# SSD branch: turning the x and B blocks token-major through DRAM and 2-byte DMA transposes, with new flip times

A Trainium2 kernel in Tile, reviewed for correctness before it was run.

## The reference

~~~python
import math
import jax, jax.numpy as jnp
from jax import lax
import numpy as np
D_MODEL = 1024
BATCH = 1
SEQ = 512
DEPTH = 1
SSD_EXPAND = 2
D_INNER = SSD_EXPAND * D_MODEL
SSD_HEAD_DIM = 64
SSD_HEADS = D_INNER // SSD_HEAD_DIM
SSD_GROUPS = 8
SSD_STATE = 128
SSD_CONV = 5
SSD_CHUNK = 128
CONV_DIM = D_INNER + 2 * SSD_GROUPS * SSD_STATE
ATTN_HEAD_DIM = 64
ATTN_Q_HEADS = D_MODEL // ATTN_HEAD_DIM
ATTN_KV_HEADS = 4
ATTN_WIDTH = ATTN_Q_HEADS * ATTN_HEAD_DIM
KV_WIDTH = ATTN_KV_HEADS * ATTN_HEAD_DIM
WINDOW = 128
BLOCK = 128
N_BUCKETS = 32
MAX_DISTANCE = 128
D_FF = 4 * D_MODEL
EPS = 1e-6
IN_SPLITS = (D_INNER, CONV_DIM, 2 * SSD_HEADS, ATTN_WIDTH, KV_WIDTH, KV_WIDTH, 2 * D_MODEL)
N_IN = sum(IN_SPLITS)
kernel_name = 'hybrid_ssd_swa_encoder'
def rmsnorm(x, g):
    xf = x.astype(jnp.float32)
    y = xf * lax.rsqrt(jnp.mean(xf * xf, axis=-1, keepdims=True) + EPS)
    return (y * g.astype(jnp.float32)).astype(x.dtype)
def split_cols(t, sizes):
    idx, acc = [], 0
    for s in sizes[:-1]:
        acc += s
        idx.append(acc)
    return jnp.split(t, idx, axis=-1)
def depthwise_conv(u, w, b):
    pad = (SSD_CONV - 1) // 2
    y = lax.conv_general_dilated(u, w.astype(u.dtype), window_strides=(1,), padding=[(pad, pad)],
                                 dimension_numbers=('NWC', 'WIO', 'NWC'),
                                 feature_group_count=u.shape[-1])
    return y + b.astype(u.dtype)
def segsum_exp(a):
    cs = jnp.cumsum(a, axis=-1)
    diff = cs[..., :, None] - cs[..., None, :]
    L = a.shape[-1]
    mask = jnp.tril(jnp.ones((L, L), dtype=bool))
    return jnp.exp(jnp.where(mask, diff, -jnp.inf))
def ssd_scan(x, dt, a, b, c):
    Bsz, S, G, R, P = x.shape
    N = b.shape[-1]
    nc, L = S // SSD_CHUNK, SSD_CHUNK
    x = x.reshape(Bsz, nc, L, G, R, P)
    dt = dt.reshape(Bsz, nc, L, G, R)
    b = b.reshape(Bsz, nc, L, G, N)
    c = c.reshape(Bsz, nc, L, G, N)
    a_dt = jnp.moveaxis(dt * a, 2, -1)
    a_cs = jnp.cumsum(a_dt, axis=-1)
    xdt = x * dt[..., None]
    decay = segsum_exp(a_dt)
    cb = jnp.einsum('bclgn,bcsgn->bcgls', c, b)
    y_diag = jnp.einsum('bcgls,bcgrls,bcsgrp->bclgrp', cb, decay, xdt)
    decay_states = jnp.exp(a_cs[..., -1:] - a_cs)
    states = jnp.einsum('bclgn,bcgrl,bclgrp->bcgrpn', b, decay_states, xdt)
    chunk_decay = jnp.exp(a_cs[..., -1])
    def step(h, inp):
        st, dec = inp
        return h * dec[..., None, None] + st, h
    h0 = jnp.zeros((Bsz, G, R, P, N), x.dtype)
    _, prev = lax.scan(step, h0, (jnp.moveaxis(states, 1, 0), jnp.moveaxis(chunk_decay, 1, 0)))
    prev = jnp.moveaxis(prev, 0, 1)
    y_off = jnp.einsum('bclgn,bcgrpn,bcgrl->bclgrp', c, prev, jnp.exp(a_cs))
    return (y_diag + y_off).reshape(Bsz, S, G, R, P)
def gated_rmsnorm(y, z, w):
    u = y * jax.nn.silu(z.astype(jnp.float32))
    ug = u.reshape(u.shape[:-1] + (SSD_GROUPS, D_INNER // SSD_GROUPS))
    ug = ug * lax.rsqrt(jnp.mean(ug * ug, axis=-1, keepdims=True) + EPS)
    return ug.reshape(u.shape) * w.astype(jnp.float32)
def ssd_branch(z, xbc, dt_raw, conv_w, conv_b, dt_bias, a_log, d_skip, norm_w, w_out):
    Bsz, S = z.shape[:2]
    G, R, P, N = SSD_GROUPS, SSD_HEADS // SSD_GROUPS, SSD_HEAD_DIM, SSD_STATE
    xbc = jax.nn.silu(depthwise_conv(xbc, conv_w, conv_b))
    xs, bs, cs = split_cols(xbc, (D_INNER, G * N, G * N))
    xs = xs.astype(jnp.float32).reshape(Bsz, S, G, R, P)
    bs = bs.astype(jnp.float32).reshape(Bsz, S, G, N)
    cs = cs.astype(jnp.float32).reshape(Bsz, S, G, N)
    dt = jax.nn.softplus(dt_raw.astype(jnp.float32).reshape(Bsz, S, 2, G, R)
                         + dt_bias.astype(jnp.float32).reshape(2, G, R))
    a = -jnp.exp(a_log.astype(jnp.float32)).reshape(2, G, R)
    y_fwd = ssd_scan(xs, dt[:, :, 0], a[0], bs, cs)
    fl = lambda t: jnp.flip(t, axis=1)
    y_bwd = fl(ssd_scan(fl(xs), fl(dt[:, :, 1]), a[1], fl(bs), fl(cs)))
    y = y_fwd + y_bwd + xs * d_skip.astype(jnp.float32).reshape(G, R, 1)
    y = gated_rmsnorm(y.reshape(Bsz, S, D_INNER), z, norm_w)
    return y.astype(z.dtype) @ w_out
def t5_bucket(rel):
    nb = N_BUCKETS // 2
    max_exact = nb // 2
    ret = jnp.where(rel > 0, nb, 0)
    n = jnp.abs(rel)
    nf = jnp.maximum(n, 1).astype(jnp.float32)
    large = max_exact + (jnp.log(nf / max_exact) / math.log(MAX_DISTANCE / max_exact)
                         * (nb - max_exact)).astype(jnp.int32)
    large = jnp.minimum(large, nb - 1)
    return ret + jnp.where(n < max_exact, n, large)
def window_attention(q, k, v, sink, rel_table):
    Bsz, S = q.shape[:2]
    nb = S // BLOCK
    rep = ATTN_Q_HEADS // ATTN_KV_HEADS
    qb = q.reshape(Bsz, nb, BLOCK, ATTN_KV_HEADS, rep, ATTN_HEAD_DIM)
    def band(t):
        t = t.reshape(Bsz, S, ATTN_KV_HEADS, ATTN_HEAD_DIM)
        t = jnp.pad(t, ((0, 0), (BLOCK, BLOCK), (0, 0), (0, 0)))
        t = t.reshape(Bsz, nb + 2, BLOCK, ATTN_KV_HEADS, ATTN_HEAD_DIM)
        return jnp.concatenate([t[:, :-2], t[:, 1:-1], t[:, 2:]], axis=2)
    kb, vb = band(k), band(v)
    logits = jnp.einsum('bnqgrd,bnkgd->bngrqk', qb, kb).astype(jnp.float32) * (ATTN_HEAD_DIM ** -0.5)
    i = jnp.arange(BLOCK)[:, None]
    j = jnp.arange(3 * BLOCK)[None, :]
    rel = j - BLOCK - i
    bias = rel_table[t5_bucket(rel)].astype(jnp.float32)
    bias = jnp.transpose(bias, (2, 0, 1)).reshape(ATTN_KV_HEADS, rep, BLOCK, 3 * BLOCK)
    kpos = jnp.arange(nb)[:, None] * BLOCK + j - BLOCK
    valid = (jnp.abs(rel) <= WINDOW)[None] & ((kpos >= 0) & (kpos < S))[:, None, :]
    logits = jnp.where(valid[None, :, None, None], logits + bias, -jnp.inf)
    sink_l = sink.astype(jnp.float32).reshape(1, 1, ATTN_KV_HEADS, rep, 1, 1)
    m = jnp.maximum(jnp.max(logits, axis=-1, keepdims=True), sink_l)
    p = jnp.exp(logits - m)
    p = p / (jnp.sum(p, axis=-1, keepdims=True) + jnp.exp(sink_l - m))
    out = jnp.einsum('bngrqk,bnkgd->bnqgrd', p.astype(v.dtype), vb)
    return out.reshape(Bsz, S, ATTN_WIDTH)
def setup_inputs(seed: int = 0) -> dict:
    key = jax.random.key(seed)
    ks = jax.random.split(key, 24)
    f32 = jnp.float32
    nrm = lambda k, shape, s: jax.random.normal(k, shape, f32) * s
    gain = lambda k, shape: 1.0 + 0.05 * jax.random.normal(k, shape, f32)
    dt0 = jnp.exp(jax.random.uniform(ks[10], (DEPTH, 2, SSD_HEADS), f32, math.log(1e-3), math.log(1e-1)))
    return {
        'x': jax.random.normal(ks[0], (BATCH, SEQ, D_MODEL), f32),
        'pre_mix_norm': gain(ks[1], (DEPTH, D_MODEL)),
        'w_in': nrm(ks[2], (DEPTH, D_MODEL, N_IN), D_MODEL ** -0.5),
        'b_gate': nrm(ks[3], (DEPTH, 2 * D_MODEL), 0.1),
        'conv_w': nrm(ks[4], (DEPTH, SSD_CONV, 1, CONV_DIM), SSD_CONV ** -0.5),
        'conv_b': nrm(ks[5], (DEPTH, CONV_DIM), 0.02),
        'dt_bias': dt0 + jnp.log(-jnp.expm1(-dt0)),
        'a_log': jnp.log(jax.random.uniform(ks[6], (DEPTH, 2, SSD_HEADS), f32, 1.0, 16.0)),
        'd_skip': gain(ks[7], (DEPTH, SSD_HEADS)),
        'ssd_norm': gain(ks[8], (DEPTH, D_INNER)),
        'w_ssd_out': nrm(ks[9], (DEPTH, D_INNER, D_MODEL), D_INNER ** -0.5),
        'attn_sink': nrm(ks[11], (DEPTH, ATTN_Q_HEADS), 0.5),
        'rel_bias_table': nrm(ks[12], (N_BUCKETS, ATTN_Q_HEADS), 0.5),
        'w_attn_out': nrm(ks[13], (DEPTH, ATTN_WIDTH, D_MODEL), ATTN_WIDTH ** -0.5),
        'w_o': nrm(ks[14], (DEPTH, D_MODEL, D_MODEL), D_MODEL ** -0.5),
        'post_mix_norm': gain(ks[15], (DEPTH, D_MODEL)),
        'pre_mlp_norm': gain(ks[16], (DEPTH, D_MODEL)),
        'w_mlp_in': nrm(ks[17], (DEPTH, D_MODEL, D_FF), D_MODEL ** -0.5),
        'w_mlp_out': nrm(ks[18], (DEPTH, D_FF, D_MODEL), D_FF ** -0.5),
        'post_mlp_norm': gain(ks[19], (DEPTH, D_MODEL)),
    }
def reference(x, pre_mix_norm, w_in, b_gate, conv_w, conv_b, dt_bias, a_log, d_skip, ssd_norm,
              w_ssd_out, attn_sink, rel_bias_table, w_attn_out, w_o, post_mix_norm,
              pre_mlp_norm, w_mlp_in, w_mlp_out, post_mlp_norm):
    for l in range(DEPTH):
        h = rmsnorm(x, pre_mix_norm[l])
        proj = h @ w_in[l]
        z, xbc, dt_raw, q, k, v, gates = split_cols(proj, IN_SPLITS)
        y_ssd = ssd_branch(z, xbc, dt_raw, conv_w[l], conv_b[l], dt_bias[l], a_log[l],
                           d_skip[l], ssd_norm[l], w_ssd_out[l])
        y_attn = window_attention(q, k, v, attn_sink[l], rel_bias_table) @ w_attn_out[l]
        g = jax.nn.sigmoid((gates + b_gate[l]).astype(jnp.float32)).astype(x.dtype)
        g_ssd, g_attn = g[..., :D_MODEL], g[..., D_MODEL:]
        mixed = (g_ssd * y_ssd + g_attn * y_attn) @ w_o[l]
        x = x + rmsnorm(mixed, post_mix_norm[l])
        h = rmsnorm(x, pre_mlp_norm[l])
        f = jnp.square(jax.nn.relu(h @ w_mlp_in[l])) @ w_mlp_out[l]
        x = x + rmsnorm(f, post_mlp_norm[l])
    return x
_drawn_inputs = setup_inputs
def setup_inputs(seed=0):
    import zlib
    import numpy as np
    out = dict(_drawn_inputs(seed))
    spreads = {}
    factors = {'d_skip': 3.011, 'attn_sink': 8.0, 'conv_b': 2.76}
    for name, (base, spread) in spreads.items():
        noise = np.random.default_rng([zlib.crc32(name.encode()), seed]).standard_normal(out[name].shape)
        drawn = base * np.exp(spread * noise) if base else spread * noise
        out[name] = __import__('jax').numpy.asarray(drawn.astype(out[name].dtype))
    for name, factor in factors.items():
        out[name] = (out[name] * factor).astype(out[name].dtype)
    return out
~~~

## The kernel before

This version passed the check below.

Parts that the change does not touch are left out, as marked.

~~~python
import math
from collections import deque
from contextlib import ExitStack
import numpy as np
import concourse.bass as bass
import concourse.tile as tile
from concourse import mybir
F32 = mybir.dt.float32
F32R = mybir.dt.float32r
U16 = mybir.dt.uint16
AF = mybir.ActivationFunctionType
ALU = mybir.AluOpType
AX = mybir.AxisListType
PSUM = bass.MemoryType.PSUM
DRAM = bass.MemoryType.DRAM
S, D = 512, 1024
NT = 4
EPS = 1e-6
NEG = -1.0e30
C_Z, C_X, C_B, C_C, C_DT = 0, 2048, 4096, 5120, 6144
C_Q, C_K, C_V, C_GS, C_GA = 6208, 7232, 7488, 7744, 8768
CHUNKS = (1, 0, 2, 3)
ORDER = "xxBCzz"
SLOTS, RAW, SPL, PP = 83, 3, 3, 3
LO = {n: [[(0, 256), (1, 256)], [(0, 256), (1, 256)]] for n in ("B11", "B21", "B22", "T1", "T2", "T3", "T4")}
LAST_LO = dict(LO, **{n: [LO[n][0], [(0, 512)]] for n in ('T1', 'T2', 'T3', 'T4')})
MIX_ORDER, MOST = (0, 4, 2, 6, 1, 5, 3, 7), 3
MIX_LO = {n: [[(0, 512)], [(0, 512)]] for n in LO}
SPLIT_Y = ((0, 5, 6), (5, 10, 4), (10, 14, 2))
Y_BANK = ["ps"] * 8
YLO = ["pppp"] * 8
MIX_FAR = (2,3,5,6,8,9,11,12)
MIX_LEAD = (('B11', 4), ('B21', 3), ('B22', 2), ('B12', 2))
PP_BANKS = {("o", "Z"), (3, "Z")}
PAIRS = (1, 0), (2, 3)
JOINED = (0, 3, 4, 5, 6, 7)
ALONE = (7,)
HALVES, HALF_PP, FLIP1, HALF_LO = 4, 3, 1, "pppp"
FAR, AHEAD = (2,3,5,6,8,9,11,12,), 5
BACK = 3
IN_BANK = range(8)
END, END_BANK = 256, "ps"
SHARED = ((3, 2, 1), (4, 3, 1))
CLOSING = ("S4", 0), ("S3", 0), ("S4", 1), ("A22", 0), ("S3", 1), ("A22", 1)
PIECES = 3
WARM = 8
V_CHUNKS = ((0, 2), (2, 5), (5, 8))
W_CHUNKS = ((0, 1), (1, 2), (2, 3), (3, 5), (5, 8))
PLAIN, SCALE_AT, RAW_Q = 1, 3.5, 2
COLD = 5000.0
RATE, EARLY, START, LAND, TURN = 260, 370, 20000, 2500, 200
OUTPUT = 350
SCAN = dict(load=1, weigh=(-2, -0.5), states=(0, 1), prep=(0, 1.5, 3, 4.5), outs=(2.5, 5.5), rms=9, finish=12,
            x_flip=2, b_flip=2)
LAST = dict(SCAN, prep=(0, 1, 3, 4), outs=(2.5, 5.5), rms=8, finish=11)
HEADS = dict(scores=0, flip=2, values=3.5)
BUCKET_STARTS = (1, 2, 3, 4, 5, 6, 7, 8, 12, 16, 23, 32, 46, 64, 91)
def buckets():
    rel = np.arange(512) - 255
    bucket = np.searchsorted(np.array(BUCKET_STARTS), np.abs(rel), side="right")
    return np.where(rel > 0, bucket + 16, bucket), np.abs(rel) > 128
def packed(given):
    rows = lambda n: given[n].reshape(-1, 128)
    xt, wv = given["x"][0].T.reshape(8, 128, 512), np.concatenate(
        [given["w_in"][0][:, c:c + n].reshape(8, 128, n) for c, n in ((C_V, 256), (C_DT, 64))], axis=2)
    piece = lambda k0, k1: wv[k0:k1].transpose(1, 0, 2).reshape(128, -1)
    cv = np.concatenate([rows(n) for n in ("conv_w", "conv_b", "b_gate", "ssd_norm", "pre_mlp_norm")]).T
    row = np.concatenate([given[n].reshape(-1) for n in ("dt_bias", "a_log", "attn_sink", "d_skip")])
    bucket, far = buckets()
    bias = np.ascontiguousarray(given["rel_bias_table"][bucket].T)
    bias[:, far] = NEG
    blocks = lambda a: np.ascontiguousarray(a.reshape(-1, 8, 128, a.shape[1] // 128, 128).transpose(3, 0, 2, 1, 4))
    w_in = given["w_in"][0]
    mats = {"w_in": np.concatenate([w_in[:, :C_DT], w_in[:, C_Q:]], axis=1)}
    mats.update({n: given[n][0] for n in ("w_attn_out", "w_ssd_out", "w_mlp_in")})
    first = np.concatenate([rows("pre_mix_norm").T, piece(0, 1)], axis=1)
    wv = np.concatenate([a.reshape(-1) for a in (first, *(piece(*c) for c in W_CHUNKS[1:]))])
    return {**{n + "_b": blocks(a) for n, a in mats.items()}, "cv": np.ascontiguousarray(cv), "row": row, "bias": bias,
            "xt": np.ascontiguousarray(xt), "wv": wv}
class Slots:
    def __init__(self, pool, n, tags):
        self.pool, self.free, self.slot, self.n, self.tags = pool, deque(range(n)), {}, 0, tags
    def get(self, name, shape=(128, 512), dtype=F32):
        s = self.free.popleft()
        self.n += 1
        t = self.pool.tile(list(shape), dtype, tag=f"s{s}", name=f"{name}_{self.n}", bufs=1)
        self.tags[t.tensor.name] = f"s{s}", 1
        self.slot[id(t)] = (s, t)
        return t
    def put(self, *tiles):
        for t in tiles:
            self.free.append(self.slot.pop(id(t))[0])
class Planner:
    HOLD = 4000
    OVERLAP = {"ACT": 95, "DVE": 78, "POOL": 37, "PE": 0, "SP": 0}
    AFTER = {"ACT": 35, "DVE": 34, "POOL": 80, "PE": 53, "SP": 60}
    def __init__(self, instructions, tags):
# ... lines 98 to 102 left out
        self.cost = [self.duration(n) for n in range(len(self.ins))]
        self.kind = [self.matmul_kind(n) if e == "PE" else None for n, e in enumerate(self.eng)]
        self.awaited, n0 = {}, None
        self.runs, last = [], None
        for n, k in enumerate(self.kind):
            if k is None:
                continue
            if k[1] and last == n0:
# ... lines 111 to 113 left out
            n0 = n
            last = n if k[1] else None
        for run in self.runs:
            needed = set().union(*(self.pre[n] for n in run)) - set(run)
# ... lines 118 to 123 left out
    def change(a, b):
        t = 0 if a is None or a[1] == b[1] else 190 if b[1] else 147
        return t + (87 if a is not None and b[0] and not a[0] else 0)
    def next_matmul(self, some, ready, done, t, kind):
        now = sorted(n for n in some if ready[n] <= t)
        now = [n for n in now if all(done[m] <= t for m in self.awaited.get(n, ()))] or now
        first = now[0]
        if kind is None or self.kind[first] == kind:
            return first
        same = [n for n in now if self.kind[n] == kind]
        if not kind[0]:
            other = [n for n in now if not self.kind[n][0]]
            return (same or other or now)[0]
        return same[0] if same and min(ready[n] for n in now if self.kind[n] != kind) > t - self.HOLD else first
    @staticmethod
    def operands(aps):
        return [b for a in aps if (b := getattr(a, "bass_ap", None)) is not None]
    @staticmethod
    def region(ap):
        dims = [list(d) for d in ap.ap]
        step = dims[0][0]
        if step == 0 or ap.tensor.name.startswith(("csT", "csE", "rrow", "srow")):
            lo = ap.offset
            hi = lo + sum(s * (n - 1) for s, n in dims)
# ... lines 148 to 150 left out
        for s, n in dims[1:]:
            at = [a + s * k for a in at for k in range(n)] if s not in (1, -1) or len(at) > 1 else at
            if s in (1, -1) and len(at) == 1 and len(dims) == 2:
                a = at[0] if s == 1 else at[0] - n + 1
# ... lines 155 to 161 left out
    def depend(self):
        self.pre = [set() for _ in self.ins]
        live, users, ring, seen, first, base, after = {}, {}, {}, {}, {}, {}, {}
        self.turn = [set() for _ in self.ins]
        for n, i in enumerate(self.ins):
            for write, aps in ((False, i.ins), (True, i.outs)):
                for ap in self.operands(aps):
# ... lines 169 to 189 left out
                    for u, w, q0, q1, k in live[name]:
                        hit = q0 < p1 and p0 < q1 and k & m
                        if u != n and (hit and (w or write) or psum):
                            self.pre[n].add(u)
                        if not (u != n and (psum or write and hit and p0 <= q0 and q1 <= p1 and k & ~m == 0)):
                            kept.append((u, w, q0, q1, k))
                    if not any(u in self.pre[n] for u, *_ in live[name]):
# ... lines 197 to 202 left out
        self.post, self.next = [[] for _ in self.ins], [[] for _ in self.ins]
        for n, p in enumerate(self.pre):
            p.discard(n)
            self.turn[n] -= p
# ... lines 207 to 211 left out
    def duration(self, n):
# ... lines 213 to 232 left out
        if e == "ACT":
            c = (170 if psum else 205) + 0.82 * w + (175 if len(outs) > 1 else 0)
            return c + (85 if columns else 0) * (w < 512 or columns > 1), False
        if e == "POOL":
            if "pow" in str(getattr(i, "op", "")):
# ... lines 238 to 336 left out
class Quantum:
    def __init__(self, chunks, run, release=None):
        self.chunks, self.run = chunks, run
        self.release = len(chunks) if release is None else release
class Trunk:
    def __init__(self, ctx, tc, ins, out, dbg=None):
# ... lines 343 to 345 left out
        pool = lambda name, **kw: ctx.enter_context(tc.tile_pool(name=name, bufs=1, **kw))
# ... lines 347 to 362 left out
    def bank(self, tag, shape=(128, 512)):
        bufs = {"pp": PP, "ps": 8 - PP}[tag]
        t = self.pm.tile([128, 512], F32, tag=tag, name=self.name(tag), bufs=bufs)
        self.tags[t.tensor.name] = tag, bufs
        return t
    def const(self, name, shape, dtype=F32):
        return self.cp.tile(list(shape), dtype, tag=name, name=name)
    def tmp(self, tag, shape, bufs=2, dtype=F32):
        t = self.cp.tile(list(shape), dtype, tag=tag, name=self.name(tag), bufs=bufs)
# ... lines 372 to 387 left out
    def mm(self, out, lhsT, rhs, start, stop, more=False):
        self.nc.tensor.matmul(out, lhsT, rhs, start=start, stop=stop, skip_group_check=more)
    def tr(self, out, src):
        n = src.shape[0]
        self.nc.tensor.transpose(out, src, self.ident[:n, :n])
    def mm3(self, ps, a, b, first, last, more=False):
        self.mm(ps, a[0], b[0], first, False, more)
        self.mm(ps, a[0], b[1], False, False, more)
        self.mm(ps, a[1], b[0], False, last, more)
    def split(self, hi, lo, src, scale=None):
        nc = self.nc
        if scale is None:
# ... lines 400 to 407 left out
    def at(self, q, fn):
        self.acts.setdefault(max(q, self.now), []).append(fn)
    def later(self, d, fn):
        self.at(self.now + 1 + d, fn)
    def add(self, *quanta):
        self.quanta.extend(quanta)
    def weight_parts(self):
        hi = self.wp.tile([128, 1024], F32R, tag="wh", name=self.name("wh"), bufs=SPL)
        self.tags[hi.tensor.name] = "wh", SPL
        lo = self.wp.tile([128, 1024], F32R, tag="wl", name=self.name("wl"), bufs=SPL)
        self.tags[lo.tensor.name] = "wl", SPL
        return hi, lo
    def chunk_raw(self, i):
# ... lines 421 to 424 left out
        raw = self.wp.tile([128, 1024], F32, tag="wr", name=self.name("wr"), bufs=RAW)
# ... lines 426 to 428 left out
    def chunk_split(self, i):
# ... lines 430 to 435 left out
        hi = self.wp.tile([128, 1024], F32R, tag="wh", name=self.name("wh"), bufs=SPL)
# ... lines 437 to 444 left out
        lo = self.wp.tile([128, 1024], F32R, tag="wl", name=self.name("wl"), bufs=SPL)
# ... lines 446 to 468 left out
    def chain(self):
        plan = Planner(self.nc.cur_bb.bb.instructions, self.tags)
        info = mybir.DependencyInfo(mybir.DependencyClass.NoSync, mybir.DependencyReason.DATA)
        for order in plan.plan().values():
            for a, b in zip(order, order[1:]):
                self.tc.add_manual_dep(plan.ins[b], plan.ins[a].name, info, reason="planned order")
# ... lines 475 to 506 left out
    def v_quanta(self):
# ... lines 508 to 513 left out
        def chunk(k0, k1):
            kk, g = k1 - k0, 8 if k0 == 0 else 0
            raw = []
            def loads():
                r = self.wp.tile([128, 1024], F32, tag="wr", name=self.name("wr"), bufs=RAW)
# ... lines 519 to 597 left out
    def raw_tokens(self):
        nc = self.nc
        for k, x in enumerate(self.xt):
            g = self.gT[:, k:k + 1]
            if k < PLAIN:
                for c in (slice(0, 256), slice(256, 512)):
                    nc.vector.tensor_scalar(self.xg[k][:, c], x[:, c], self.g0 if k == 0 else g, None, op0=ALU.mult)
            hi, lo = self.hr[k]
            for c in (slice(0, 256), slice(256, 512)) if k == 1 else (slice(0, 512),):
                self.split_by(hi[:, c], lo[:, c], x[:, c], g)
        for t in range(4):
# ... lines 609 to 611 left out
    def load_tokens(self, t):
        xs = [self.slots.get("x") for _ in range(2)]
        for j, x in enumerate(xs):
            self.nc.sync.dma_start(x, self.d_x[0, t * 128:(t + 1) * 128, j * 512:(j + 1) * 512])
        return xs
    def token_scale(self, t, xt):
# ... lines 618 to 627 left out
    def scale_tokens(self, ones):
        nc = self.nc
        get, put = self.slots.get, self.slots.put
        rb = self.bank("pp")
        for t in range(4):
            dg = get("dg", (128, 128))
            nc.vector.tensor_scalar(dg, self.ident, self.rst0[:, t:t + 1], None, op0=ALU.mult)
            self.mm(rb[:, t * 128:(t + 1) * 128], ones, dg, True, True)
            put(dg)
        self.rb = get("rb")
        nc.scalar.copy(self.rb, rb)
        for k in range(8):
            x = self.xt[k]
            hi, lo = self.h[k]
            nc.vector.scalar_tensor_tensor(x, x, self.gT[:, k:k + 1], rb, op0=ALU.mult, op1=ALU.mult)
            nc.scalar.copy(hi, x)
            for c in (slice(0, 256), slice(255, 512)):
                nc.gpsimd.tensor_tensor(lo[:, c], x[:, c], hi[:, c].bitcast(F32), op=ALU.subtract)
        put(*self.xt, *self.xg)
    def transpose_split(self, src, name, tag="ps"):
        ps = self.bank(tag)
        for t in range(NT):
            self.tr(ps[:, t * 128:(t + 1) * 128], src(t))
        hi, lo = self.slots.get(name, dtype=F32R), self.slots.get(name, dtype=F32R)
        self.split(hi, lo, ps)
# ... lines 653 to 656 left out
    def scan_constants(self):
# ... lines 658 to 660 left out
        for i in range(2):
            a = slice(i * 64, (i + 1) * 64)
            nc.vector.tensor_copy(self.dcol[a], dsk[a].rearrange("p (b u) -> p b u", u=2)[:, :, i])
        self.ones_r = self.const("ones_r", [128, 128], F32R)
        nc.scalar.copy(self.ones_r, self.ones)
    def norm_rows(self, name):
        g = [self.slots.get(name) for _ in range(2)]
# ... lines 668 to 670 left out
    def vectors(self):
        nc = self.nc
        self.cv = self.const("cv", [128, 232])
        nc.sync.dma_start(self.cv, self.d_cv)
        nc.gpsimd.tensor_scalar(self.cv[:, :224], self.cv[:, :224], 0.5, None, op0=ALU.mult)
        self.wtap = lambda t, b: self.cv[:, t * 32 + b:t * 32 + b + 1]
        self.cbias = lambda b: self.cv[:, 160 + b:161 + b]
# ... lines 678 to 680 left out
    def dt_math(self):
# ... lines 682 to 688 left out
        v, r, p, al = w
        bank = self.bank("ps")
        e, s2 = (bank[:, a:a + 256].rearrange("p (c h) -> p c h", c=4) for a in (0, 256))
        nc.scalar.activation(r, v, AF.Abs)
        nc.scalar.activation(e, r, AF.Exp, scale=-1.0)
# ... lines 694 to 706 left out
        def sums():
            pc = self.bank("ps")
            pc3 = pc[:, :256].rearrange("p (c h) -> p c h", c=4)
            self.mm(pc3[:, :, 0:32], self.U, al[:, :, 0:32], True, True)
            self.mm(pc3[:, :, 32:64], self.L, al[:, :, 32:64], True, True)
            pt = self.bank("ps")
            self.mm(pt[:, :256], self.ones, al, True, True)
            nc.vector.tensor_copy(self.cs, pc3)
            nc.scalar.activation(self.ncs, self.cs, AF.Copy, scale=-1.0)
            pt3 = pt[:, :256].rearrange("p (c h) -> p c h", c=4)
            nc.scalar.activation(self.dec, pt3, AF.Exp)
            nc.vector.tensor_tensor(self.coef, pt3, self.cs, op=ALU.subtract)
# ... lines 719 to 721 left out
        def rows():
            px = self.bank("ps")
            for c in range(4):
                self.tr(px[:64, c * 128:(c + 1) * 128], self.cs[:, c, :])
            csr, cse = get("csr"), get("cse")
            nc.vector.tensor_copy(csr[:64], px[:64])
            nc.scalar.activation(cse[:64], px[:64], AF.Exp)
            self.csT = self.dp.tile([64, 512], F32, name="csT")
            self.csE = self.dp.tile([64, 512], F32, name="csE")
            chunks = lambda a: a.rearrange("p (c t) -> p c t", c=4)
            nc.sync.dma_start(self.inside(self.csT, 0, [128, 64], [8192, 4], [1, 128]), chunks(csr[:64]))
            for i in range(2):
                nc.sync.dma_start(self.inside(self.csE, 4096 * i, [128, 32], [8192, 4], [1, 128]), chunks(cse[i:64:2]))
            put(csr, cse)
            self.show("dt", self.dt)
            self.show("cs", self.cs)
        self.later(4, sums)
        self.later(5, rows)
    def kv_quanta(self):
        nc = self.nc
        get = self.slots.get
        self.KH, self.KL = [], []
        def k_done(ps):
            nc.vector.tensor_tensor(ps, ps, self.rb, op=ALU.mult)
            H, L = ([get(n, dtype=F32R) for _ in range(2)] for n in ("KH", "KL"))
            a, b = slice(0, 64), slice(64, 128)
            nc.scalar.copy(H[0], ps)
            nc.vector.tensor_tensor(L[0], ps, H[0].bitcast(F32), op=ALU.subtract)
            for c in (b, a):
                nc.scalar.copy(H[1][c], ps[b])
                nc.scalar.copy(L[1][c], L[0][b])
            nc.scalar.copy(H[0][b], ps[a])
            nc.scalar.copy(L[0][b], L[0][a])
            self.KH += H
            self.KL += L
        hh = lambda: self.hr
        return [self.cm(self.d_w_in_b, C_K - 64 + 128 * i, hh, k_done) for i in range(2)]
    def backward(self, ap):
        return ap.rearrange("p (n t) -> p n t", t=128)[:, :, ::-1]
    def q_quantum(self, i):
        nc = self.nc
        blocks = lambda ap: ap.rearrange("p (n t) -> p n t", t=128)
        raw = i < RAW_Q
        def done(ps):
            if raw:
                nc.vector.scalar_tensor_tensor(ps, ps, 0.125, self.rb, op0=ALU.mult, op1=ALU.mult)
            for u in range(2):
                a = slice(u * 64, u * 64 + 64)
                b = slice(64 - u * 64, 128 - u * 64)
                q = self.slots.get("Q", dtype=F32R)
                if raw:
                    self.Q[2 * i + u] = q
                    back = self.backward(ps[a])
                    nc.scalar.copy(blocks(q[a]), back)
                    nc.vector.tensor_tensor(blocks(q[b]), back, blocks(q[a]).bitcast(F32), op=ALU.subtract)
                    continue
                self.Q[2 * i + u] = q
                back = self.backward(ps[a])
                nc.scalar.activation(blocks(q[a]), back, AF.Copy, scale=0.125)
                nc.vector.scalar_tensor_tensor(blocks(q[b]), back, 0.125, blocks(q[a]).bitcast(F32), op0=ALU.mult, op1=ALU.subtract)
            if i == RAW_Q - 1:
                self.slots.put(self.rb, *sum(self.hr, ()))
        return self.cm(self.d_w_in_b, C_Q - 64 + 128 * i, lambda: self.hr if raw else self.h, done)
    def attn_bias(self, h):
        bt = self.bt[h] = self.slots.get("bt", (128, 384))
        base = self.d_bias[h:h + 1]
        self.nc.sync.dma_start(bt, bass.AP(tensor=base.tensor, offset=base.offset, ap=[[1, 128], [1, 384]]))
    @staticmethod
    def halves(t, *dims):
        return t.bitcast(U16)[:, :2 * t.shape[-1]] if not dims else t.bitcast(U16)[:, :math.prod(dims)].rearrange(
            "p (b r) -> p b r", b=dims[0])
    def turned(self, src, w, land):
        nc = self.nc
        d = self.slots.get("dp")
        apart = d.bitcast(U16)[:, :2 * w]
        nc.vector.tensor_copy(apart.rearrange("p (u k) -> p u k", u=2),
                              src.bitcast(U16)[:, :2 * w].rearrange("p (k u) -> p u k", u=2))
        z = self.dp.tile([128, 2 * w], U16, name=self.name("zt"))
        nc.sync.dma_start(z, apart)
        self.slots.put(d)
        land(z.rearrange("p (u k) -> (p u) k", u=2))
    def attn_scores(self, h):
        nc = self.nc
        q, j = self.Q.pop(h), h // 4
        bt = self.bt.pop(h)
        mx, sm, es = (self.tmp(n, [128, 4], 4) for n in ("mx", "sm", "es"))
        P, own = [], []
        for n in range(4):
            j0, j1 = (128 if n == 0 else 0), (256 if n == 3 else 384)
            k0, w = n * 128 - 128 + j0, j1 - j0
            ps = self.bank("ps")
            tok = slice(n * 128, (n + 1) * 128)
            self.mm(ps[:, :w], q[:, tok], self.KH[j][:, k0:k0 + w], True, False)
            self.mm(ps[:, :w], q[:, tok], self.KL[j][:, k0:k0 + w], False, True)
            own.append(own[0] if n == 3 else self.slots.get("P"))
            p = own[n][:, 256:] if n == 3 else own[n]
            nc.vector.tensor_tensor_reduce(p[:, :w], ps[:, :w], bt[:, j0:j1], -1.0, self.nsink[:, h:h + 1],
                                           ALU.add, ALU.min, mx[:, n:n + 1])
            P.append((p, w))
        self.slots.put(q, bt)
        if h % 4 == 3:
            self.slots.put(self.KH[j], self.KL[j])
        for n in range(4):
            p, w = P[n]
            nc.scalar.activation(p[:, :w], p[:, :w], AF.Exp, bias=mx[:, n:n + 1], scale=-1.0, accum_out=sm[:, n:n + 1])
        nc.scalar.activation(es, mx, AF.Exp, bias=self.sink[:, h:h + 1])
        nc.vector.tensor_tensor(sm, sm, es, op=ALU.add)
        nc.vector.reciprocal(sm, sm)
        row = self.dp.tile([1, 512], F32, name=f"srow{h}")
        nc.sync.dma_start(row.rearrange("o (p n) -> (o p) n", n=4), sm)
        self.P[h] = P, own[:3], row
    def attn_flip(self, h):
        P, own, row = self.P.pop(h)
        self.T[h] = P, own, row
        for p, w in zip(own, (512, 384, 384)):
            self.turned(p, w, lambda z, p=p, w=w: self.nc.sync.dma_start_transpose(self.halves(p, w // 128, 256), z))
    def attn_values(self, k):
        T = [self.T.pop(2 * k + u) for u in range(2)]
        j = k // 2
        r = self.slots.get("rs")
        for u in range(2):
            self.nc.sync.dma_start(r[u * 64:(u + 1) * 64], self.inside(T[u][2], 0, [0, 64], [1, 512]))
        po = self.bank("ps")
        for n in range(4):
            nb = T[0][0][n][1] // 128
# ... lines 847 to 853 left out
        hi, lo = self.slots.get("ah", dtype=F32R), self.slots.get("al", dtype=F32R)
        blocks = lambda ap: ap.rearrange("p (n t) -> p n t", t=128)
        self.nc.vector.tensor_tensor(blocks(po), blocks(po), r.rearrange("p (t n) -> p n t", n=4), op=ALU.mult)
        self.slots.put(r)
        self.split(blocks(hi), blocks(lo), self.backward(po))
        self.at_.append((hi, lo))
        if k == 7:
            self.slots.put(*self.V)
    def gate_quantum(self, m, dst):
        def done(ps):
            t = dst[m] = self.slots.get("gate")
            self.nc.scalar.activation(t, ps, AF.Tanh, bias=self.gbias(m), scale=0.5)
        return self.cm(self.d_w_in_b, C_GS - 64 + m * 128, lambda: self.h, done)
    def attn_out_quantum(self, m):
        def done(ps):
            t = self.gate[8 + m]
            self.nc.vector.scalar_tensor_tensor(t, t, 1.0, ps, op0=ALU.add, op1=ALU.mult)
            if m == 7:
                for hi, lo in self.at_:
                    self.slots.put(hi, lo)
        return self.cm(self.d_w_attn_out_b, m * 128, lambda: self.at_, done)
    def conv(self, u, ps, b):
        nc = self.nc
        nc.scalar.activation(u, ps, AF.Identity, scale=self.wtap(2, b), bias=self.cbias(b))
        for t in (0, 1, 3, 4):
            d = t - 2
            a, e = max(0, -d), S - max(0, d)
            nc.vector.scalar_tensor_tensor(u[:, a:e], ps[:, a + d:e + d], self.wtap(t, b), u[:, a:e],
                                           op0=ALU.mult, op1=ALU.add)
    def silu2(self, out, half, scale=1.0):
        th = self.slots.get("th")
        self.nc.scalar.activation(th, half, AF.Tanh, scale=scale)
        self.nc.vector.scalar_tensor_tensor(out, th, 1.0, half, op0=ALU.add, op1=ALU.mult)
        self.slots.put(th)
    def ssd_quanta(self, g):
        nc = self.nc
        get, put = self.slots.get, self.slots.put
        st = self.grp[g] = {"u": [], "x": [], "w": []}
        def x_flip():
            for t2 in range(2):
                pt = self.bank("ps")
                for t in range(2):
                    for i in range(2):
                        tok = slice((2 * t2 + t) * 128, (2 * t2 + t + 1) * 128)
                        self.tr(pt[:, t * 256 + i * 128:t * 256 + (i + 1) * 128], st["u"][i][:, tok])
                x = get("x")
                nc.scalar.copy(x, pt)
                st["x"].append(x)
                w = get("w", (128, 2, 2, 128))
                for i in range(2):
                    u = st["u"][i][:, t2 * 256:(t2 + 1) * 256].rearrange("p (c t) -> p c t", c=2)
                    nc.scalar.activation(w[:, :, i], u, AF.Copy, scale=self.dcol[:, 2 * g + i:2 * g + i + 1])
                st["w"].append(w)
            put(*st["u"])
        def x_done(i):
            def done(ps):
                u = get("u")
                self.conv(u, ps, 2 * g + i)
                self.silu2(u, u)
                st["u"].append(u)
                if i == 1:
                    self.later(SCAN["x_flip"], x_flip)
            return done
        def b_flip():
            pt = self.bank("ps")
            for t in range(4):
                self.tr(pt[:, t * 128:(t + 1) * 128], st["B"][:, t * 128:(t + 1) * 128])
            st["bt"] = get("bt", dtype=F32R), get("bt", dtype=F32R)
            self.split(*st["bt"], pt)
        def bc_done(key, blk):
            def done(ps):
                u = get(key)
                self.conv(u, ps, blk)
                self.silu2(u, u)
                st[key] = u
                if key == "B":
                    self.later(SCAN["b_flip"], b_flip)
            return done
        def z_done(i):
            def done(ps):
                if i == 0:
                    st["z"] = [get("z", (128, 2, 2, 128)) for _ in range(2)]
                th = get("th")
                nc.scalar.activation(th, ps, AF.Tanh, scale=0.5)
                for j in range(2):
                    half = lambda ap: ap[:, j * 256:(j + 1) * 256].rearrange("p (c t) -> p c t", c=2)
                    nc.vector.scalar_tensor_tensor(st["z"][j][:, :, i], half(th), 1.0, half(ps), op0=ALU.add, op1=ALU.mult)
                put(th)
            return done
        hh = lambda: self.h
        x, rest = [self.cm(self.d_w_in_b, C_X + 256 * g + 128 * i, hh, x_done(i)) for i in range(2)], [
            self.cm(self.d_w_in_b, C_B + 128 * g, hh, bc_done("B", 16 + g)),
            self.cm(self.d_w_in_b, C_C + 128 * g, hh, bc_done("C", 24 + g)),
        ]
        z = [self.cm(self.d_w_in_b, C_Z + 256 * g + 128 * i, hh, z_done(i)) for i in range(2)]
        pool = {"x": x, "B": rest[:1], "C": rest[1:], "z": z}
        return [pool[k].pop(0) for k in ORDER]
    def ssd_steps(self, g):
        nc = self.nc
        get, put = self.slots.get, self.slots.put
        st = self.grp[g]
        hd = slice(4 * g, 4 * g + 4)
        v4 = lambda ap: ap.rearrange("p (h c) -> p h c", h=4)
        dirs = {0: (0,), 1: (0, 1), 2: (0, 1), 3: (1,)}
        cols = lambda ds: slice(ds[0] * 256, ds[-1] * 256 + 256)
        by_dir = lambda t, c: t[:, c, :].rearrange("p (d h) -> p d h", d=2)[:, :, hd]
        xs = lambda c: st["x"][c // 2][:, (c % 2) * 256:(c % 2 + 1) * 256]
        ch, ps = [{} for _ in range(4)], {}
        def weigh(cs):
            st.setdefault("xd", {})
            for c in cs:
# ... lines 965 to 969 left out
                sl = cols(dirs[c])
                nc.scalar.copy(hi[:, sl], xd[:, sl])
                nc.vector.tensor_tensor(lo[:, sl], xd[:, sl], hi[:, sl].bitcast(F32), op=ALU.subtract)
                put(xd)
        def state(c):
            xd, p = st["xd"].pop(c), self.bank("ps")
            sl, tok = cols(dirs[c]), slice(c * 128, (c + 1) * 128)
            self.mm3(p[:, sl], [b[:, tok] for b in st["bt"]], [x[:, sl] for x in xd], True, True)
            put(*xd)
            return p
        def states0():
            st["pv"] = [get("pv") for _ in range(3)]
            p = state(0)
            nc.scalar.copy(st["pv"][0][:, 0:256], p[:, 0:256])
            p = state(3)
            nc.scalar.copy(st["pv"][1][:, 256:512], p[:, 256:512])
        def states1():
            a, b, e = st["pv"]
            lo, hi = slice(0, 256), slice(256, 512)
            def carry(d, src, src_chunk, dst, part):
                sl = (lo, hi)[d]
# ... lines 991 to 999 left out
        def load(c):
            def run():
                ch[c]["r"] = get("rf"), get("rb")
                for d, r in enumerate(ch[c]["r"]):
                    nc.sync.dma_start(r, self.inside(self.csT, 8192 * c + 4096 * d + 512 * g, [0, 128], [1, 512]))
                E = ch[c]["E"] = get("E", (128, 2, 2, 128))
                d0, nd = dirs[3 - c][0], len(dirs[3 - c])
                for i in range(2):
                    nc.sync.dma_start(E[i * 64:(i + 1) * 64, d0:d0 + nd].rearrange("p d j t -> p d (j t)"),
                                      self.inside(self.csE, 8192 * c + 4096 * i + 2048 * d0 + 256 * g, [0, 64], [2048, nd], [1, 256]))
            return run
        def prep(c):
            def run():
                tok = slice(c * 128, (c + 1) * 128)
                rf, rb = ch[c]["r"]
                pc = self.bank("ps")
                self.mm(pc[:, :128], st["B"][:, tok], st["C"][:, tok], True, True)
                cb = get("cb", (128, 2, 128))
                nc.vector.tensor_tensor(cb, pc[:, :128].unsqueeze(1).to_broadcast([128, 2, 128]), self.UL, op=ALU.mult)
# ... lines 1019 to 1033 left out
        def off(j):
            for c in PAIRS[j]:
                yo = self.bank("ps").rearrange("p (d i t) -> p d i t", d=2, i=2)
                for d in dirs[3 - c]:
                    for i in range(2):
                        S = st["enter"][c][:, d * 256 + i * 128:d * 256 + (i + 1) * 128]
                        self.mm(yo[:, d, i], S, st["C"][:, c * 128:(c + 1) * 128], True, True)
                ch[c]["yo"] = yo
        def diag(j):
            yd = ch[j]["yd"] = self.bank("ps").rearrange("p (c i t) -> p c i t", c=2, i=2)
            for c in PAIRS[j]:
                x, m = xs(c), ch[c]["m"]
# ... lines 1046 to 1050 left out
        def scaled(j):
            for c in PAIRS[j]:
                dd = slice(dirs[3 - c][0], dirs[3 - c][-1] + 1)
                E, yo = ch[c]["E"], ch[c]["yo"]
                if g not in IN_BANK:
# ... lines 1056 to 1088 left out
        def outs(j):
            def run():
                off(j)
                if g in IN_BANK or j == 0 and g in JOINED:
                    scaled(j)
                if j == 0 and g in JOINED:
# ... lines 1095 to 1105 left out
        def rms():
            ps = self.bank("ps")
            for n, part in enumerate(st["sq"]):
                self.mm(ps, self.ones_r, part, n == 0, n == 1)
            r = st["rstd"] = get("rstd")
            nc.scalar.copy(r[:1], ps[:1])
            col = self.tmp("rcol", [128, 4], 2)
            row = self.dp.tile([2, 512], F32, name=f"rrow{g}")
            as_col = lambda i: row[i:i + 1].rearrange("o (p j) -> (o p) j", j=4)
            nc.sync.dma_start(row[0:1], r[:1])
            nc.sync.dma_start(col, as_col(0))
            self.rsqrt_mean(col, col, 1024)
            nc.sync.dma_start(as_col(1), col)
            self.bcast_row(r, row[1:2], 512)
            put(*st["sq"])
# ... lines 1121 to 1220 left out
    def mixed(self, t, j, ps, col):
# ... lines 1222 to 1257 left out
        for i in range(2):
            nc.vector.tensor_scalar(h2[i], x1[i], rs[:, 3:4], None, op0=ALU.mult)
            self.x1d[t, i] = self.dp.tile([128, 512], F32, name=f"x1d{t}{i}")
            nc.sync.dma_start(self.x1d[t, i], x1[i])
            put(x1[i])
        if t == 3:
            put(*self.g2)
    def flip_h2(self, t2):
        nc = self.nc
        if t2 == 0:
# ... lines 1268 to 1329 left out
    def up_halves(self, n):
        w = self.d_w_mlp_in_b
        held, banks = [], []
        def chunk(n, m):
# ... lines 1334 to 1336 left out
            def loads():
                r = self.wp.tile([128, 1024], F32, tag="wr", name=self.name("wr"), bufs=RAW)
# ... lines 1339 to 1351 left out
        def weights(m, k):
# ... lines 1353 to 1355 left out
            return [a[:, k % 4 * 128:(k % 4 + 1) * 128] for a in held[m][k // 4]]
        def product(m, t2):
            tok = slice(t2 * 256, (t2 + 1) * 256)
            for k in range(8):
# ... lines 1360 to 1541 left out
    def build(self):
# ... lines 1543 to 1591 left out
        self.run_quanta()
def hybrid_encoder_kernel(ctx, tc, ins, out, dbg=None):
    Trunk(ctx, tc, ins, out, dbg).build()
_INS = ["x", "pre_mix_norm", "w_in", "b_gate", "conv_w", "conv_b", "dt_bias", "a_log", "d_skip", "ssd_norm",
        "w_ssd_out", "attn_sink", "rel_bias_table", "w_attn_out", "w_o", "post_mix_norm", "pre_mlp_norm",
        "w_mlp_in", "w_mlp_out", "post_mlp_norm"]
def kernel(**inputs):
# ... lines 1599 to 1604 left out
    for name, a in plain + list(packed(given).items()):
        arrays[f"in_{name}"] = a
        args[name] = nc.dram_tensor(f"in_{name}", a.shape, mybir.dt.from_np(a.dtype), kind="ExternalInput").ap()
    out = nc.dram_tensor("out_0", (1, S, D), F32, kind="ExternalOutput").ap()
# ... lines 1609 to 1613 left out
~~~

## The change

The change takes the transposes of the convolved x and B blocks off the tensor engine and out of PSUM. Each fp32 block is parted by ScalarE into low and high 16-bit halves, written to a DRAM tile, and read back by `dma_start_transpose` so that the halves meet again as transposed fp32 words. The path is the `turned` helper that attention already uses, now with a choice of copying engine. The flips start one quantum earlier to cover the DMA latency.

~~~diff
--- before.py
+++ after.py
@@ -50,9 +50,9 @@
 COLD = 5000.0
 RATE, EARLY, START, LAND, TURN = 260, 370, 20000, 2500, 200
 OUTPUT = 350
 SCAN = dict(load=1, weigh=(-2, -0.5), states=(0, 1), prep=(0, 1.5, 3, 4.5), outs=(2.5, 5.5), rms=9, finish=12,
-            x_flip=2, b_flip=2)
+            x_flip=1, b_flip=1, x_turn=1)
 LAST = dict(SCAN, prep=(0, 1, 3, 4), outs=(2.5, 5.5), rms=8, finish=11)
 HEADS = dict(scores=0, flip=2, values=3.5)
 BUCKET_STARTS = (1, 2, 3, 4, 5, 6, 7, 8, 12, 16, 23, 32, 46, 64, 91)
 def buckets():
@@ -789,13 +789,13 @@
     @staticmethod
     def halves(t, *dims):
         return t.bitcast(U16)[:, :2 * t.shape[-1]] if not dims else t.bitcast(U16)[:, :math.prod(dims)].rearrange(
             "p (b r) -> p b r", b=dims[0])
-    def turned(self, src, w, land):
+    def turned(self, src, w, land, copy=None):
         nc = self.nc
         d = self.slots.get("dp")
         apart = d.bitcast(U16)[:, :2 * w]
-        nc.vector.tensor_copy(apart.rearrange("p (u k) -> p u k", u=2),
+        (copy or nc.vector.tensor_copy)(apart.rearrange("p (u k) -> p u k", u=2),
                               src.bitcast(U16)[:, :2 * w].rearrange("p (k u) -> p u k", u=2))
         z = self.dp.tile([128, 2 * w], U16, name=self.name("zt"))
         nc.sync.dma_start(z, apart)
         self.slots.put(d)
@@ -890,37 +890,39 @@
         get, put = self.slots.get, self.slots.put
         st = self.grp[g] = {"u": [], "x": [], "w": []}
         def x_flip():
             for t2 in range(2):
-                pt = self.bank("ps")
-                for t in range(2):
-                    for i in range(2):
-                        tok = slice((2 * t2 + t) * 128, (2 * t2 + t + 1) * 128)
-                        self.tr(pt[:, t * 256 + i * 128:t * 256 + (i + 1) * 128], st["u"][i][:, tok])
-                x = get("x")
-                nc.scalar.copy(x, pt)
-                st["x"].append(x)
                 w = get("w", (128, 2, 2, 128))
                 for i in range(2):
                     u = st["u"][i][:, t2 * 256:(t2 + 1) * 256].rearrange("p (c t) -> p c t", c=2)
                     nc.scalar.activation(w[:, :, i], u, AF.Copy, scale=self.dcol[:, 2 * g + i:2 * g + i + 1])
                 st["w"].append(w)
             put(*st["u"])
+        def x_turn(i):
+            if i == 0:
+                st["x"] = [get("x") for _ in range(2)]
+            def land(z):
+                for t2, x in enumerate(st["x"]):
+                    blocks = self.halves(x, 2, 512)[:, :, i * 256:(i + 1) * 256]
+                    nc.sync.dma_start_transpose(blocks, z[:, t2 * 256:(t2 + 1) * 256])
+            self.turned(st["u"][i], 512, land, nc.scalar.copy)
         def x_done(i):
             def done(ps):
                 u = get("u")
                 self.conv(u, ps, 2 * g + i)
                 self.silu2(u, u)
                 st["u"].append(u)
                 if i == 1:
+                    for k in range(2):
+                        self.later(SCAN["x_turn"], lambda k=k: x_turn(k))
                     self.later(SCAN["x_flip"], x_flip)
             return done
         def b_flip():
-            pt = self.bank("ps")
-            for t in range(4):
-                self.tr(pt[:, t * 128:(t + 1) * 128], st["B"][:, t * 128:(t + 1) * 128])
+            pt = get("Bt")
+            self.turned(st["B"], 512, lambda z: nc.sync.dma_start_transpose(self.halves(pt, 4, 256), z), nc.scalar.copy)
             st["bt"] = get("bt", dtype=F32R), get("bt", dtype=F32R)
             self.split(*st["bt"], pt)
+            put(pt)
         def bc_done(key, blk):
             def done(ps):
                 u = get(key)
                 self.conv(u, ps, blk)
~~~

## The check

The check is the build for the chip, then a run in the instruction-level simulator with its race detector on. The run must end, and the outputs must be finite and agree with the reference within bounds. The ways it can end:

A. it passes
B. a data race: two accesses to the same memory (SBUF, PSUM or DRAM) that nothing orders, a PSUM bank conflict among them
C. a semaphore race: a wait that different increments can meet, or an increment or clear that is not ordered with a wait and can change what the wait sees
D. deadlock or hang: instructions wait on each other for ever, whether the build finds the cycle, the simulator stops, or the run times out
E. NaN or inf turns up in an output or on the way
F. wrong values: finite, but they differ from the reference by more than the check allows
G. a read of memory that was never written or still holds another tile's data, or an access out of bounds
H. the build refuses the kernel: no space, an operand or instruction that the hardware rules do not allow, or a check of the builder such as low-precision accumulation
I. the chip stops the program with an error

## The review, before the run

**Layout of x (most index work).** `apart` holds 512 low halves, then 512 high halves. `z.rearrange("p (u k) -> (p u) k", u=2)` is therefore [256, 512] with row 2p+u.

For `t2`, the source is `z[:, t2*256:(t2+1)*256]`, 256 rows by 256 tokens. The destination is `halves(x, 2, 512)[:, :, i*256:(i+1)*256]`, shape [128, 2, 256]. Token b·128+q of row 2p+u lands at u16 column b·512 + i·256 + 2p + u, which is fp32 column b·256 + i·128 + p.

The old code put `u[i]` at `t * 256 + i * 128`, the same place. The four transposes (two `i`, two `t2`) cover both x tiles exactly once, so nothing stays unwritten.

**Layout of B.** `halves(pt, 4, 256)` covers all 1024 u16 columns. Column b·128+p holds B[p, b·128+q], as the four PE transposes gave.

**Transpose operands.** The dtype is 2 bytes, there are 256 source rows, and the destination offsets are 0 or 512 bytes, so 32-byte alignment holds. The destination is in SBUF. The strided middle dimension and the 512-byte source rows in a 1024-byte pitch are new compared with attention. They are ordinary access patterns and dim 0 still carries the partitions.

All transposes are issued from `nc.sync`. The Trainium skill's DMA page warns of corruption between different transposing streams; only one stream exists here.

**ScalarE copy of uint16.** Values reach 65535 and would be exact even through fp32, which is exact below 2^24. They are read as integers, so no NaN pattern can arise from a half-word. Source step 2 and the three-dimensional pattern are plain.

**Lifetimes.** `x_done` appends `x_turn(0)`, `x_turn(1)`, then `x_flip` to one quantum, because `x_turn=1` equals `x_flip=1`. `put(*st["u"])` thus follows both reads of `u`, and `lambda k=k` binds the index.

`put(d)` follows the DMA that reads `d`, and `put(pt)` follows `split`. Tile orders the ACT copy, the DRAM write, the transposes and the readers through its tile accesses. A later owner of a slot waits for the release.

Both flips now come one quantum earlier than before, so `weigh` and `state` still find `st["x"]` and `st["bt"]` filled at trace time.

**Split source in SBUF.** `split` formerly read PSUM and now reads `pt` in SBUF. Its operands are full tiles from partition 0, so no quadrant mismatch appears.

**PSUM.** Three bank uses per group disappear and no new writer or reader is added.

**Slots.** `get` does `self.free.popleft()`, so exhaustion of the 83 slots would stop the build.
- In the x path the peak is still u 2 + x 2 + w 2 = 6. The temporary `dp` is returned before `w` is taken.
- In `b_flip` the peak above B rises from 2 to 3 (`Bt` and two `bt`).
- Starting one quantum earlier holds two more slots for x and two more for B during that quantum.

The slack cannot be read from the shown lines, so this stays a real risk.

**Planner order (least trusted place).** `chain` adds manual edges in planned order, so a dependency that `Planner.region` misses could contradict Tile's own. `x` is now written through u16 views in interleaved halves and read as fp32.

If the masks are in elements without scaling, a reader of fp32 columns 0–255 would not see the `i == 1` transpose, whose u16 columns are 256–511 and 768–1023. Attention never exposed this, because its u16 writes span the whole range its readers use.

A cycle would still need the reader planned ahead of something that the second transpose waits for. The second ACT copy needs about 0.82·1024 + 205, or 1.05 µs. The first half must pass two DMAs of about 2 µs each before any reader looks ready. The two copies are adjacent in the trace, so the second chain is normally planned well before that. Tile itself still places the true waits, so a race does not follow.

**DRAM tiles.** Each `zt` has its own name. The write mask 0–1023 over partitions 0–127 meets both sliced reads, so write-before-read is seen.

Chances: A 0.77, B 0.02, C 0.01, D 0.06, E 0.01, F 0.03, G 0.01, H 0.08, I 0.01.

Forecast: A

## The result

The version deadlocked.

~~~text
DeadlockException: Deadlock detected!
Tile wr_632_6476 (needed by I-6477, InstDMACopy from kernel.py::428) is waiting for a slot of tag 'wr' of pool 'wp' (bufs=3); all of that tag's slots are held by wr_616_6279, wr_621_6340, wr_625_6398.
Tile pp_640_6536 (needed by I-6537, InstMatmult from kernel.py::389) is waiting for a slot of tag 'pp' of pool 'pm' (bufs=3); all of that tag's slots are held by pp_620_6309, pp_624_6355, pp_631_6449.
If the tiles on a line above must be live at the same time, raise bufs= for their tag or give some of them another tag.
  line 1611, in kernel: with tile.TileContext(nc, schedule_with_timeline_sim=True) as tc, ExitStack() as ctx:
~~~

## The repair

A later version passed the same check. Against the failing version:

~~~diff
--- before.py
+++ after.py
@@ -142,18 +142,25 @@
     def region(ap):
         dims = [list(d) for d in ap.ap]
         step = dims[0][0]
         if step == 0 or ap.tensor.name.startswith(("csT", "csE", "rrow", "srow")):
             lo = ap.offset
             hi = lo + sum(s * (n - 1) for s, n in dims)
             return 0, 1, ((1 << (hi - lo + 1)) - 1) << lo
         p0, f0 = divmod(ap.offset, step)
         at = [f0]
+        if ap.dtype == U16:
+            for s, n in dims[1:]:
+                at = [a + s * k for a in at for k in range(n)]
+            m = 0
+            for a in {a // 2 for a in at}:
+                m |= 1 << a
+            return p0, p0 + dims[0][1], m
         for s, n in dims[1:]:
             at = [a + s * k for a in at for k in range(n)] if s not in (1, -1) or len(at) > 1 else at
             if s in (1, -1) and len(at) == 1 and len(dims) == 2:
                 a = at[0] if s == 1 else at[0] - n + 1
                 return p0, p0 + dims[0][1], ((1 << n) - 1) << a
             if s in (1, -1) and len(at) == 1:
                 at = [at[0] + s * k for k in range(n)]
         m = 0
         for a in at:
~~~

## Why

**Fault.** `Planner.region` builds its masks from raw access-pattern numbers: `p0, f0 = divmod(ap.offset, step)`, then `at = [a + s * k for a in at for k in range(n)]`. Nothing shown scales them by dtype. A u16 view of an fp32 tile is therefore counted in half-words, while fp32 accesses to the same tile are counted in words.

The new x path is the first shown to fill a tile through such a view in separate, interleaved pieces. In `land`, the destination `self.halves(x, 2, 512)[:, :, i*256:(i+1)*256]` gives these columns:

| Transpose | Planner mask | True fp32 words |
|---|---|---|
| `i = 0` | 0–255, 512–767 | 0–127, 256–383 |
| `i = 1` | 256–511, 768–1023 | 128–255, 384–511 |

`xs(c)` reads words 0–255 for an even chunk and 256–511 for an odd one, and each truly needs both transposes. The planner gives an even chunk an edge to `i = 0` only, and an odd chunk an edge to `i = 1` only.

The B path and attention are unharmed. Their u16 writes start at 0 and span at least the words that are read.

**From missing edge to message.** `chain` turns each planned engine order into fixed edges with `add_manual_dep`. Tile keeps the true dependencies, so a reader of an even chunk may be fixed early on its engine and still wait for the `i = 1` transpose.

In code order the holders come first. `wr_616`, `wr_621` and `wr_625` precede `wr_632`, and `pp_620`, `pp_624` and `pp_631` precede `pp_640`. The later tile of each tag waits for the earlier ones to be released, and they are released only after their readers run.

The cycle that fits is as follows:
- The x reader blocks its engine while it waits for the `i = 1` transpose.
- Readers of the held `wr` and `pp` tiles stand behind it, directly or through other engines.
- The load into `wr_632` and the matmul into `pp_640` therefore get no slot.
- The `i = 1` transpose, or the DRAM write before it, stands behind such a load in the planned DMA order.

**Repair.** The added `if ap.dtype == U16:` branch expands every dimension and records `a // 2`, so the masks become words. Both transposes then hit both readers, and the planner cannot place a reader of x before either transpose. This cures the missing edges.

For the true u16 DRAM tile `zt` the halving is only coarser, and write and reads still overlap. Every line of the repair belongs to the fix. It leaves `bufs=3`, `x_flip=1`, `b_flip=1` and `x_turn=1` alone, so neither the slot counts nor the earlier flips were the fault in themselves. Raising `bufs`, as the tool suggests, would leave the missing edges in place (not run).

**Not settled.** The message names neither x nor a transpose. Which group, which chunk and which reader closed the cycle is not shown. `weigh` is the likely reader, but the lines of it that would read `xs` are left out, as is the load at line 428.

## On a chip

Here the build refuses the program, so nothing reaches a chip. If the same order were emitted, engines would wait on each other for ever; the Trainium skill's "Debugging Trainium Hangs" page lists unsatisfiable dependencies or semaphore waits as a cause of kernel hangs. That this order would hang on silicon is inferred and not run.

## The review in hindsight

The review found the faulty mask: "a reader of fp32 columns 0–255 would not see the `i == 1` transpose". It also saw that Tile still places the true waits. It then forecast A and gave D 0.06.

The step that went wrong was the dismissal: "The two copies are adjacent in the trace, so the second chain is normally planned well before that." For the second chain it weighed only the ACT copy against the first chain's two DMAs, and assumed that the second chain's own DMAs would follow without delay. Trace adjacency does not fix the planned order: the shown `next_matmul` takes its candidates from the instructions with `ready[n] <= t` (how `plan` orders the other engines is left out). `for order in plan.plan().values()` then fixes an order for every engine it plans; `AFTER` lists SP among the engines. The second DRAM write and transposes could therefore be fixed behind a DMA that waits for a slot.

The "if" could also have been narrowed by reading: the printed expansion of `at` contains no dtype. Neither does `divmod(ap.offset, step)`, which stood in a left-out line and is seen in the context of the repair. Once a true edge is missing from a planner whose order is imposed, an estimate of latencies cannot rule out a cycle. Tags with three slots (`SLOTS, RAW, SPL, PP = 83, 3, 3, 3` gives `RAW` and `PP` as 3) leave little room to absorb the inversion.

The worry about the 83 `Slots` did not come true. No tag of that pool is in the message.

## What to carry to other kernels

When a kernel imposes its own instruction order, its dependency model must see every true dependency, because a missed edge can turn into a deadlock while the framework's own waits stay correct. When a change writes part of a tile through a view of another dtype, compute the masks of writer and reader in one unit, bytes or words, and check that each reader meets every writer of the bytes it reads. A slot deadlock names the tags that ran out, which need not be the buffer whose ordering is wrong; look for an order inversion before raising `bufs`.
